# A change to a kernel

A Trainium2 kernel in Tile for eight cores. Each change is traced through the code before it is run; then its result is given, and at the end why.

## The inputs

From the reference program:

~~~python
D_MODEL = 1024
BATCH = 1
SEQ = 256
DEPTH = 2
HEAD_DIM = 64
N_HEADS_A = 4
N_HEADS_B = 6
N_HEADS_C = 6
WIDTH_A = N_HEADS_A * HEAD_DIM
WIDTH_B = N_HEADS_B * HEAD_DIM
WIDTH_C = N_HEADS_C * HEAD_DIM
MIX_WIDTH = WIDTH_A + WIDTH_B + WIDTH_C
DIFF_DIM = HEAD_DIM // 2
ROPE_THETA = 500000.0
ROPE_FRACTION = 4
Q_BLOCK = 128
DILATED_CONFIGS = ((128, 1), (512, 4), (2048, 16))
SW_BLOCK = 64
GRID_W = 64
NA_ROWS_MAX = 8
NA_COLS = 16
D_FF_DENSE = 2816
N_EXPERTS = 8
TOP_K = 2
D_FF_EXPERT = 3584
N_DENSE = (DEPTH + 1) // 2
N_MOE = DEPTH // 2
DEEPNORM_ALPHA = (2 * DEPTH) ** 0.25
DEEPNORM_BETA = (8 * DEPTH) ** -0.25
LN_EPS = 1e-5
NEG = -1e30
kernel_name = 'hybrid_diff_dilated_natten_moe_encoder'
_drawn_inputs = setup_float32
def setup_float32(seed: int = 0) -> dict:
    key = jax.random.key(0)
    ks = jax.random.split(key, 18)
    D = D_MODEL
    f32 = jnp.float32
    def nrm(k, shape, scale):
        return jax.random.normal(k, shape, f32) * scale
    col_scale = np.ones(3 * MIX_WIDTH, np.float32)
    off = 0
    for w in (WIDTH_A, WIDTH_B, WIDTH_C):
        col_scale[off + 2 * w: off + 3 * w] = DEEPNORM_BETA
        off += 3 * w
    return {
        'x': nrm(ks[0], (BATCH, SEQ, D), 1.0),
        'w_in': nrm(ks[1], (DEPTH, D, 3 * MIX_WIDTH), D ** -0.5) * jnp.asarray(col_scale),
        'w_out': nrm(ks[2], (DEPTH, MIX_WIDTH, D), MIX_WIDTH ** -0.5 * DEEPNORM_BETA),
        'beta_mix': 1.0 + nrm(ks[3], (DEPTH, MIX_WIDTH), 0.02),
        'diff_lambda': nrm(ks[4], (DEPTH, 4, DIFF_DIM), 0.1),
        'diff_norm_g': 1.0 + nrm(ks[5], (DEPTH, HEAD_DIM), 0.02),
        'na_rpb': nrm(ks[6], (DEPTH, N_HEADS_C, 2 * NA_ROWS_MAX - 1, 2 * NA_COLS - 1), 0.02),
        'ln1_g': 1.0 + nrm(ks[7], (DEPTH, D), 0.02),
        'ln1_b': nrm(ks[8], (DEPTH, D), 0.02),
        'ln2_g': 1.0 + nrm(ks[9], (DEPTH, D), 0.02),
        'ln2_b': nrm(ks[10], (DEPTH, D), 0.02),
        'ffn_w_gate': nrm(ks[11], (N_DENSE, D, D_FF_DENSE), D ** -0.5),
        'ffn_w_up': nrm(ks[12], (N_DENSE, D, D_FF_DENSE), D ** -0.5),
        'ffn_w_down': nrm(ks[13], (N_DENSE, D_FF_DENSE, D), D_FF_DENSE ** -0.5 * DEEPNORM_BETA),
        'moe_w_router': nrm(ks[14], (N_MOE, D, N_EXPERTS), D ** -0.5),
        'moe_w_gate': nrm(ks[15], (N_MOE, N_EXPERTS, D, D_FF_EXPERT), D ** -0.5),
        'moe_w_up': nrm(ks[16], (N_MOE, N_EXPERTS, D, D_FF_EXPERT), D ** -0.5),
        'moe_w_down': nrm(ks[17], (N_MOE, N_EXPERTS, D_FF_EXPERT, D), D_FF_EXPERT ** -0.5 * DEEPNORM_BETA),
    }
def setup_float32(seed=0):
    import zlib
    import numpy as np
    out = dict(_drawn_inputs(seed))
    spreads = {}
    factors = {'beta_mix': 7.239, 'diff_lambda': 3.895, 'diff_norm_g': 8.0, 'na_rpb': 64.0}
    for name, (base, spread) in spreads.items():
        noise = np.random.default_rng([zlib.crc32(name.encode()), seed]).standard_normal(out[name].shape)
        drawn = base * np.exp(spread * noise) if base else spread * noise
        out[name] = __import__('jax').numpy.asarray(drawn.astype(out[name].dtype))
    for name, factor in factors.items():
        out[name] = (out[name] * factor).astype(out[name].dtype)
    return out
def setup_inputs():
    return {k: jnp.asarray(v).astype(jnp.bfloat16) for k, v in setup_float32(0).items()}
~~~

## The kernel

This version passes the check below. Parts that the changes do not touch are left out, as marked.

~~~python
import math
import numpy as np
import ml_dtypes
import concourse.bass as bass
from concourse import mybir
BF = mybir.dt.bfloat16
F32 = mybir.dt.float32
I32 = mybir.dt.int32
ALU = mybir.AluOpType
AF = mybir.ActivationFunctionType
AX = mybir.AxisListType
ALL = [list(range(8))]
NEG = -1e30
ALPHA = 4 ** 0.25
EPS = 1e-5
GUW = 10752
NMIN = 48
S8 = ("core_a", "core_b", "hbm")
def input_shard_spec():
    return {
        "w_out": (None, S8, None),
        "beta_mix": (None, S8),
        "ffn_w_gate": (None, None, S8),
        "ffn_w_up": (None, None, S8),
        "ffn_w_down": (None, S8, None),
        "moe_w_gate": (None, None, None, S8),
        "moe_w_up": (None, None, None, S8),
        "moe_w_down": (None, None, S8, None),
    }
def _bf(a):
    return np.ascontiguousarray(np.asarray(a, np.float32).astype(ml_dtypes.bfloat16))
def _kind(core):
    return "A" if core < 2 else ("B" if core < 5 else "C")
def _log_table():
    logs = np.log(np.array([1.0, 2.0, 3.0]))
    best = None
    for c in np.linspace(-2, 2, 8001):
        v = (logs + c).astype(np.float32)
        q = v.astype(ml_dtypes.bfloat16).astype(np.float32)
        d = q - v
        err = d.max() - d.min()
        if best is None or err < best[0]:
            best = (err, q)
    return best[1]
# ... lines 45 to 97 left out
    def bits(a):
        return np.ascontiguousarray(a.reshape(8, 128, -1).astype(np.float32)).view(np.uint16)
    tab = np.concatenate([_bf(perm).view(np.uint16), bits(rope), _bf(bias).reshape(8, 128, 512).view(np.uint16), bits(flags)], 2)
    return np.ascontiguousarray(tab).view(np.float32)
def kernel(tc, ins, outs):
    nc = tc.nc
    out = outs[0]
    V, A, G, T = nc.vector, nc.scalar, nc.gpsimd, nc.tensor
# ... lines 106 to 123 left out
    with contextlib.ExitStack() as es:
# ... lines 125 to 133 left out
        def after(dma, marker):
            if marker is not None:
                tc.add_manual_dep(dma.ins, marker.ins.name, mybir.DependencyInfo(
                    mybir.DependencyClass.Sync, mybir.DependencyReason.DATA), reason="prefetch")
        def order(ins, prev):
            tc.add_manual_dep(ins.ins, prev.ins.name, mybir.DependencyInfo(
                mybir.DependencyClass.NoSync, mybir.DependencyReason.SCHED_ONLY), reason="order")
        def bcast(outt, int_, **kw):
            with tc.collective(replica_groups=ALL, shared_outs=[outt], sems=1) as cc:
                (recv,) = cc.sems
                inc = cc.remote_dma_broadcast_einops(outt, int_, remote_sem=recv, **kw)
                cc.wait_inc(recv, inc, acquire=[outt])
        SPD = nc.sync.dma_start
        pid = nc.sync.partition_id()
        ge2 = (pid + 6) // 8
        ge5 = (pid + 3) // 8
        qoff = pid * 128 + ge2 * 512 + ge5 * 768
        st = ge2 * 128 + 256
        chead = (pid - 5) * ge5 * 2
        E = [mg.tile([128, GUW], BF, name=f"E{i}", tag="mg") for i in range(2)]
        wins = [E[i][:, 0:3072].rearrange("p (j k f) -> p j k f", j=3, k=8) for i in range(2)]
        wgF = E[0][:, 3072:5888].rearrange("p (k f) -> p k f", k=8)
        wuF = E[0][:, 5888:8704].rearrange("p (k f) -> p k f", k=8)
        wdF = E[1][:, 3072:6144].rearrange("p (k f) -> p k f", k=3)
        wo = [E[0][:, 8704:9728], E[1][:, 6144:7168]]
        def load_win(l, j):
            return SPD(wins[l][:, j], ins["w_in"][l].rearrange("(k p) f -> p k f", p=128)[:, :, bass.ds(qoff + j * st, 128)])
        x = ins["x"]
        pidV = nc.vector.partition_id()
        AD = nc.scalar.dma_start
        tiny = cp.tile([128, 1], F32, name="tiny")
        V.memset(tiny[:], 0.0)
        def table(fn, marker=None):
            t_ = sm.tile([128, 1], F32, name="tt")
            a_ = A.activation(t_[:], tiny[:], fn)
            after(a_, marker)
            return a_
        tb0 = table(AF.Exp)
        cb = cp.tile([128, 320], BF, name="cb")
        ident, jrev = cb[:, 0:128], cb[:, 128:256]
        selt = cb[:, 256:320].rearrange("p (c m) -> p c m", c=2)
        xtok = sp.tile([128, 2, 1024], BF, name="xtok", tag="rcv")
        SPD(xtok[:, 0, :], x[0, 0:128, :])
        SPD(cb[:], d_cb[:, :])
        SPD(xtok[:, 1, :], x[0, 128:256, :])
        load_win(0, 1)
        load_win(0, 0)
        tabf = sp.tile([128, 848], F32, name="tab")
        d_tab2 = d_tab[bass.ds(pid, 1), :, :].rearrange("o p f -> (o p) f")
        SPD(tabf[:, 0:576], d_tab2[:, 0:576])
        tab = tabf[:].bitcast(BF)
        perm = tab[:, 0:128]
        rope = tabf[:, 64:576].rearrange("p (a f) -> p a f", a=2)
        cbias = tab[:, 1152:1664].rearrange("p (c k) -> p c k", c=2)
        flg = tabf[:, 832:848]
        rt = ins["na_rpb"]
        rpb = [sp.tile([128, 2, 2, 256], BF, name=f"rg{l}") for l in range(2)]
        pidA = nc.scalar.partition_id()
        cheadA = (pidA - 5) * ((pidA + 3) // 8) * 2
        def load_rpb(l, hs, dma=SPD, ch=chead, cs=(0, 1), bs=(0, 1)):
            for h in hs:
                for c in cs:
                    for b in bs:
                        src = bass.AP(rt[0].tensor, (ch + h) * 465 + l * 6 * 465 + (6 - 2 * c + b) * 31 - 48, [[1, 64], [31, 4], [1, 64]])
                        d_ = dma(rpb[l][64 * b:64 * b + 64, h, c, :].rearrange("p (r k) -> p r k", r=4), src)
                        if dma is AD:
                            after(d_, tb0)
            return d_
        load_rpb(0, (0,), AD, cheadA)
        SPD(tabf[:, 576:848], d_tab2[:, 576:848])
        load_win(0, 2)
        load_rpb(0, (1,))
        dl = cp.tile([128, 2, 128], BF, name="dl")
        AD(dl[:], ins["diff_lambda"].rearrange("l a d -> l (a d)").partition_broadcast(128))
        bet = cp.tile([128, 2], BF, name="bet")
        AD(bet[:], ins["beta_mix"].rearrange("l p -> p l"))
        gn = cp.tile([128, 2], BF, name="gn")
        for h in range(2):
            AD(gn[64 * h:64 * h + 64, :], ins["diff_norm_g"].rearrange("l p -> p l"))
        SPD(wo[0], ins["w_out"][0])
        SPD(wgF, ins["ffn_w_gate"][0].rearrange("(k p) f -> p k f", p=128))
        xres_b = sp.tile([128, 256], BF, name="xres_b")
        for q in range(4):
            SPD(xres_b[32 * q:32 * q + 32, :], x[0, bass.ds(pid * 32, 32), 256 * q:256 * q + 256])
        SPD(wuF, ins["ffn_w_up"][0].rearrange("(k p) f -> p k f", p=128))
        selqt = cp.tile([4, 128], BF, name="selqt")
        SPD(selqt[:], d_selq[:, :])
        lnp = sp.tile([4, 4, 2, 256], BF, name="lnp", tag="xa")
        for i, nm in enumerate(("ln1_g", "ln1_b", "ln2_g", "ln2_b")):
            SPD(lnp[:, i], ins[nm].rearrange("l (q f) -> q l f", q=4))
        cf = cp.tile([128, 776], F32, name="cf")
        SPD(cf[:], d_cf[:, :])
        identf, onesb, iota, onesf = cf[:, 0:128], cf[:, 128:256], cf[:, 256:768], cf[:, 768:776]
        SPD(wdF[:, 0:2, :], ins["ffn_w_down"][0, 0:256, :].rearrange("(k p) f -> p k f", p=128))
        SPD(wdF[0:96, 2, :], ins["ffn_w_down"][0, 256:352, :])
        pending = []
        def q_(cost, fn):
            pending.append((cost, fn))
        def issue(budget, marker):
            while pending and pending[0][0] <= budget:
                cost, fn = pending.pop(0)
                budget -= cost
                after(fn(), marker)
        def issue_upto(n, marker):
            while pending and not (len(wgus) == n and pending[0][0] == 1.39 and len(pending) % 6 == 0):
                cost, fn = pending.pop(0)
                after(fn(), marker)
        wr = cp.tile([128, 8, 8], BF, name="wr")
        mb = cp.tile([128, 512], BF, name="mb")
        g2b = cp.tile([128, 2, 128], BF, name="g2b")
        upper, ones_b = mb[:, 0:128], mb[:, 128:256]
        aI = mb[:, 256:512].rearrange("p (i m) -> p i m", i=2)
        wdp = mw.tile([128, 4, 1024], BF, name="wdp")
        wgus = []
        def ld_gu(e, nm, o, h):
            if o == 0 and h == 0:
                w = mg.tile([128, GUW], BF, name="wgu", tag="mg")
                wgus.append(w)
            ks = slice(4 * h, 4 * h + 4)
            wv = wgus[e][:, 0:7680].rearrange("p (k f) -> p k f", k=8)
            d_ = SPD(wv[:, ks, o:o + 448], ins[nm][0, e].rearrange("(k p) f -> p k f", p=128)[:, ks])
            if o and h:
                merges.append((e, lambda wv=wv: G.tensor_copy(wv[:, :, 448:512], wv[:, :, 896:960])))
            return d_
        def ld_dn(e, a, n):
            return SPD(wgus[e][:, 7680:10752].rearrange("p (k f) -> p k f", k=3)[:, a:a + n], ins["moe_w_down"][0, e, a * 128:(a + n) * 128, :].rearrange("(k p) f -> p k f", p=128))
        merges = []
        def merge_upto(e, marker):
            while merges and merges[0][0] <= e:
                m_i = merges.pop(0)[1]()
                after(m_i, marker)
                if "xg" in marks and e > 2:
                    order(m_i, marks["xg"])
        for j in (1, 0, 2):
            q_(1.46, lambda j=j: load_win(1, j))
        q_(0.8, lambda: SPD(wo[1], ins["w_out"][1]))
        for e in range(8):
            for nm, o in (("moe_w_gate", 0), ("moe_w_up", 512)):
                for h in range(2):
                    q_(1.39, lambda e=e, nm=nm, o=o, h=h: ld_gu(e, nm, o, h))
                    if e == 0 and o == 0:
                        for c in range(2):
                            for b in range(2):
                                q_(0.2, lambda h=h, c=c, b=b: load_rpb(1, (h,), cs=(c,), bs=(b,)))
            q_(0.8, lambda e=e: ld_dn(e, 2, 1))
            q_(1.6, lambda e=e: ld_dn(e, 0, 2))
            if e == 2:
                for t in range(2):
                    q_(1.6, lambda t=t: SPD(wdp[64 * t:64 * t + 64], ins["moe_w_down"][0].rearrange("(j two) r d -> two r j d", two=2)[t, 384:448]))
                q_(0.45, lambda: SPD(wr[:], ins["moe_w_router"][0].rearrange("(k p) e -> p k e", p=128)))
                q_(0.36, lambda: SPD(mb[:], d_mb[:, :]))
                for i_, nm in enumerate(("ln2_g", "ln2_b")):
                    q_(0.2, lambda i_=i_, nm=nm: SPD(g2b[:, i_, :], ins[nm][1:2, bass.ds(pid * 128, 128)].rearrange("o d -> (o d)").partition_broadcast(128)))
        zero = cp.tile([128, 128], BF, name="zero")
        zmov = cp.tile([128, 512], BF, name="zmov")
        V.memset(zero[:], 0.0)
        V.memset(zmov[:], 0.0)
        marks = {}
        def warm(n, marker):
            pool_, tg_ = (pm, "m") if marks.get("pb_closed") else (pb, "big")
            wt_ = pool_.tile([128, 512], F32, name="warm", tag=tg_)
            for _ in range(n):
                after(T.matmul(wt_[:], zero[:], zmov[:], start=True, stop=True), marker)
        issue(1.5, None)
        warm(6, None)
        xT = sp.tile([128, 8, 256], BF, name="xT", tag="xc")
        for half in range(2):
            tp = pm.tile([128, 4, 256], BF, name="tp0", tag="m")
            for c in range(2):
                for k in range(4):
                    T.transpose(tp[:, k, c * 128:(c + 1) * 128], xtok[:, c, (half * 4 + k) * 128:(half * 4 + k + 1) * 128], ident)
            mk = V.tensor_copy(xT[:, half * 4:half * 4 + 4, :], tp[:])
            warm(1 + 2 * half, mk)
        nlam, fvec, dfs = [], [], []
        def make_lam(l):
            li = 0.8 - 0.6 * math.exp(-0.3 * l)
            pr = sm.tile([128, 2, 32], F32, name="pr")
            d4 = dl[:, l, :].rearrange("p (a b d) -> p a b d", a=2, b=2)
            V.tensor_tensor(pr[:], d4[:, :, 0, :], d4[:, :, 1, :], op=ALU.mult)
            ss = sm.tile([128, 2], F32, name="ss")
            V.tensor_reduce(ss[:], pr[:], axis=AX.X, op=ALU.add)
            ee = sm.tile([128, 2], F32, name="ee")
            A.activation(ee[:], ss[:], AF.Exp)
            df = cp.tile([128, 1], F32, name=f"df{l}")
            V.scalar_tensor_tensor(df[:], ee[:, 1:2], -li, ee[:, 0:1], op0=ALU.add, op1=ALU.subtract)
            nl = cp.tile([128, 1], F32, name=f"nlam{l}")
            nlam.append(nl)
            dfs.append(df)
        def finish_lam(l, mk):
            li = 0.8 - 0.6 * math.exp(-0.3 * l)
            after(G.tensor_tensor(nlam[l][:], dfs[l][:], flg[:, 0:1], op=ALU.mult), mk)
            t0 = sm.tile([128, 1], F32, name="t0")
            after(G.tensor_scalar(t0[:], gn[:, l:l + 1], 1.0 - li, -1.0, op0=ALU.mult, op1=ALU.add), mk)
            G.tensor_scalar(t0[:], t0[:], flg[:, 0:1], 1.0, op0=ALU.mult, op1=ALU.add)
            fv = cp.tile([128, 1], F32, name=f"fv{l}")
            G.tensor_tensor(fv[:], t0[:], bet[:, l:l + 1], op=ALU.mult)
            fvec.append(fv)
        vx = [sp.tile([128, 2, 2, 65], BF, name=f"vx{i}") for i in range(1)]
        V.memset(vx[0][:, :, :, 64:65], 1.0)
        lnb = sp.tile([128, 4, 2, 256], BF, name="lnb")
        def make_lnb(mk):
            for i in range(4):
                ps = pb.tile([128, 512], F32, name="ps", tag="big")
                after(T.matmul(ps[:], selqt[:], lnp[:, i].rearrange("p a f -> p (a f)"), start=True, stop=True), mk)
                A.copy(lnb[:, i].rearrange("p a f -> p (a f)"), ps[:])
        mhalf = cp.tile([128, 1], F32, name="mhalf")
        V.memset(mhalf[:], -0.5)
        make_lam(0)
        make_lam(1)
        jrevC = sp.tile([128, 128], BF, name="jrevC")
        def attention(l, mov, stat):
            w = wins[l]
            w_out = wo[l]
            qkr = []
            qk = [pm.tile([128, 256], F32, name="qk%d" % i, tag="m") for i in (1, 0)]
            def project(i, ks):
                for k in ks:
                    mm_i = T.matmul(qk[1 - i][:], w[:, i, k, :], mov(k), start=(k == 0), stop=(k == 7))
                return mm_i
            def rotate(i):
                bf = sp.tile([128, 256], BF, name="qkb%d" % i, tag="qkb%d" % i)
                A.copy(bf[:], qk[1 - i][:])
                t1 = sp.tile([128, 256], F32, name="t1", tag="t1%d" % i)
                V.tensor_tensor(t1[:], qk[1 - i][:], rope[:, 0, :], op=ALU.mult)
                rp = pm.tile([128, 256], F32, name="rp", tag="m")
                T.matmul(rp[:], perm, bf[:], start=True, stop=True)
                t2 = sp.tile([128, 256], F32, name="t2", tag="t2%d" % i)
                V.tensor_tensor(t2[:], rp[:], rope[:, 1, :], op=ALU.mult)
                r = sp.tile([128, 256], BF, name="qkr%d" % i, tag="qkr%d" % i)
                (G if l == 0 and i else V).tensor_tensor(r[:], t1[:], t2[:], op=ALU.add)
                qkr.append(r)
                if l == 0 and i == 1:
                    A.activation(jrevC[:], jrev, AF.Copy, scale=flg[:, 2:3])
            first = project(1, range(1))
            project(1, range(1, 8))
            if l:
                project(0, range(5))
                rotate(1)
                project(0, range(5, 8))
            else:
                project(0, range(8))
                rotate(1)
            rotate(0)
            kr, qr = qkr
            def values():
                v_ps = pm.tile([128, 2, 128], F32, name="v_ps", tag="m")
                for c in range(2):
                    for k in range(8):
                        v_i = T.matmul(v_ps[:, c, :], stat(k, c), w[:, 2, k, :], start=(k == 0), stop=(k == 7))
                        if l == 0:
                            order(v_i, marks["s"])
                return v_ps
            if l:
                v_ps = values()
            v_sb = vx[0]
            qm = sp.tile([128, 2, 2, 256], BF, name="qm", tag="qm")
            for m in range(2):
                V.tensor_scalar(qm[:, 0, m, :], qr[:], flg[:, 3 + m:4 + m], None, op0=ALU.mult)
            for m in range(2):
                qm_i = A.activation(qm[:, 1, m, :], qr[:], AF.Copy, scale=flg[:, 5 + m:6 + m])
            if l:
                A.copy(v_sb[:, :, :, 0:64], v_ps[:].rearrange("p c (h d) -> p c h d", h=2))
            else:
                finish_lam(0, qm_i)
                finish_lam(1, qm_i)
            p_sb = [sp.tile([128, 2, 2, 256], BF, name="p_sb%d" % h, tag="p_sb%d" % h) for h in range(2)]
            nmx = [[sm.tile([128, 2], F32, name="nmx%d%d" % (h, m)) for m in range(2)] for h in range(2)]
            small = lambda nm: [sm.tile([128, 2], F32, name=nm + str(h)) for h in range(2)]
            s1, an, rs, s0c, ssq, bas, fac = (small(nm) for nm in ("s1", "an", "rs", "s0c", "ssq", "bas", "fac"))
            pT = sp.tile([128, 2, 2, 2, 256], BF, name="pT", tag="pT")
            osq = [sp.tile([128, 64], F32, name="osq%d" % c, tag="osq%d" % c) for c in range(2)]
            o0 = [sp.tile([128, 2, 64], F32, name="o0%d" % h, tag="t1%d" % h) for h in range(2)]
            ow = [sp.tile([128, 2, 64], F32, name="ow%d" % h, tag="t2%d" % h) for h in range(2)]
            on = sp.tile([128, 2, 2, 64], BF, name="on", tag="on")
            ms_ = tc.manual_schedule(engines={mybir.EngineType.DVE, mybir.EngineType.Activation})
            ms_.__enter__()
            pts = {}
            def score(h, m):
                s_ps = pb.tile([128, 2, 256], F32, name="s_ps", tag="big")
                for c in range(2):
                    T.matmul(s_ps[:, c, :], jrev, cbias[:, c, :], start=True, stop=False)
                    T.matmul(s_ps[:, c, :], jrevC[:], rpb[l][:, h, c, :], start=False, stop=False)
                    marks["s"] = T.matmul(s_ps[:, c, :], qm[:, h, m, c * 128:(c + 1) * 128], kr[:], start=False, stop=True)
                V.tensor_reduce(nmx[h][m][:], s_ps[:], axis=AX.X, op=ALU.max, negate=True)
                if l == 0 and (h, m) == (1, 1):
                    v_ps = values()
                    A.copy(v_sb[:, :, :, 0:64], v_ps[:].rearrange("p c (h d) -> p c h d", h=2))
                for c in range(2):
                    A.activation(p_sb[h][:, m, c, :], s_ps[:, c, :], AF.Exp, bias=nmx[h][m][:, c:c + 1])
            def flip(h, m):
                pts[h, m] = pm.tile([128, 2, 256], BF, name="pt_ps", tag="m")
                for c in range(2):
                    for kc in range(2):
                        T.transpose(pts[h, m][:, kc, c * 128:(c + 1) * 128], p_sb[h][:, m, c, kc * 128:(kc + 1) * 128], ident)
                (A.copy if h else V.tensor_copy)(pT[:, h, m], pts[h, m][:])
            o_l = {}
            def weigh(h, m):
                o_l[h, m] = pb.tile([128, 2, 65], F32, name="o_ps", tag="big")
                for c in range(2):
                    for kc in range(2):
                        mko = T.matmul(o_l[h, m][:, c, :], pT[:, h, m, kc, c * 128:(c + 1) * 128], v_sb[:, kc, h, :], start=(kc == 0), stop=(kc == 1))
                return mko
            def first_map(h):
                V.tensor_scalar(an[h][:], o_l[h, 0][:, :, 64], nlam[l][:], None, op0=ALU.mult)
                V.tensor_copy(s1[h][:], o_l[h, 0][:, :, 64])
                V.scalar_tensor_tensor(s0c[h][:], s1[h][:], flg[:, 1:2], s1[h][:], op0=ALU.mult, op1=ALU.mult)
                (A.copy if h else V.tensor_copy)(o0[h][:], o_l[h, 0][:, :, 0:64])
            def inv(h):
                V.reciprocal(rs[h][:], o_l[h, 1][:, :, 64])
            def amp(h):
                V.tensor_tensor(an[h][:], an[h][:], rs[h][:], op=ALU.mult)
            def mix(h):
                for c in range(2):
                    V.scalar_tensor_tensor(ow[h][:, c, :], o_l[h, 1][:, c, 0:64], an[h][:, c:c + 1], o0[h][:, c, :], op0=ALU.mult, op1=ALU.add)
            def square(h):
                for c in range(2):
                    V.scalar_tensor_tensor(osq[c][:], ow[h][:, c, :], 1.0, ow[h][:, c, :], op0=ALU.mult, op1=ALU.mult, accum_out=ssq[h][:, c:c + 1])
            def norm(h):
                V.scalar_tensor_tensor(bas[h][:], ssq[h][:], flg[:, 8:9], s0c[h][:], op0=ALU.mult, op1=ALU.add)
                if h == 0:
                    G.tensor_tensor(fac[h][:], bas[h][:], mhalf[:].to_broadcast([128, 2]), op=ALU.pow)
                else:
                    V.reciprocal(bas[h][:], bas[h][:])
                    table(AF.Sqrt)
                    A.activation(fac[h][:], bas[h][:], AF.Sqrt)
                    if l:
                        table(AF.Exp)
            def scale_o(h):
                V.tensor_tensor(on[:, :, h, :], ow[h][:], fac[h][:].rearrange("p (c o) -> p c o", o=1).to_broadcast([128, 2, 64]), op=ALU.mult)
# ... lines 463 to 497 left out
            ot_ps = pm.tile([128, 256], BF, name="ot_ps", tag="m")
            for c in range(2):
                T.transpose(ot_ps[:, c * 128:(c + 1) * 128], on[:, c].rearrange("p h d -> p (h d)"), ident)
            oT = sp.tile([128, 256], BF, name="oT", tag="oT")
            V.tensor_scalar(oT[:], ot_ps[:], fvec[l][:], None, op0=ALU.mult)
            ms_.__exit__(None, None, None)
            return first, lambda c, hf, ps: T.matmul(ps, oT[:, c::2], w_out[:, hf * 512:(hf + 1) * 512], start=True, stop=True)
        def rs_ln(proj, xres, gi, nm, npre, pool=None):
            src = sp.tile([128, 2, 1024], BF, name="src", tag="src")
            for hf in range(2):
                for c in range(2):
                    ps = pm.tile([128, 512], F32, name="part", tag="m")
                    pj_i = proj(c, hf, ps[:])
                    mk = (V.tensor_copy if c == 0 else A.copy)(src[:, c, hf * 512:(hf + 1) * 512], ps[:])
            issue(npre, mk)
            if nm != "b":
                warm(3, pj_i)
            if nm == "c":
                router_bias(mk)
            if nm == "b":
                warm(5, mk)
            if nm == "a":
                make_lnb(mk)
            rcv = sp.tile([128, 2, 1024], BF, name="rcv" + nm, tag="rcv")
            with tc.collective(replica_groups=ALL, shared_outs=[rcv[:]], sems=2) as cc:
                incs = [cc.remote_dma_broadcast_einops(rcv[:, :, 512 * i:512 * i + 512], src[:, :, 512 * i:512 * i + 512], remote_sem=cc.sems[i], rearrange="R (S t) c f -> S (R t) c f") for i in range(2)]
                for i in range(2):
                    cc.wait_inc(cc.sems[i], incs[i], acquire=[rcv[:, :, 512 * i:512 * i + 512]])
            stp = pm.tile([128, 2], F32, name="stp", tag="m")
            T.matmul(stp[:], onesb, flg[:, 11:13], start=True, stop=False)
            y = pm.tile([128, 256], F32, name="y", tag="m")
            for q in range(4):
                for c in range(2):
                    mky = T.matmul(y[32 * q:32 * q + 32, :], selt[:, c, :], rcv[:, c, 256 * q:256 * q + 256], start=(c == 0), stop=(c == 1))
            marks["src"] = mk
            warm(4 if nm == "b" else 3, mky)
            z = sp.tile([128, 256], F32, name="z", tag="z")
            st2 = sm.tile([128, 2], F32, name="st2")
            V.scalar_tensor_tensor(z[:], xres[:], ALPHA, y[:], op0=ALU.mult, op1=ALU.add, accum_out=st2[:, 0:1])
            junk = sp.tile([128, 256], F32, name="junk", tag="zg")
            A.activation(junk[:], z[:], AF.Square, accum_out=st2[:, 1:2])
            if nm == "c":
                raw_logits(z)
            T.matmul(stp[:], onesb, st2[:], start=False, stop=True)
            var = sm.tile([128, 1], F32, name="var")
            mean = sm.tile([128, 2], F32, name="mean")
            mk = V.tensor_copy(mean[:], stp[:])
            if nm != "c":
                warm(4 if nm == "a" else 5, mk)
            V.scalar_tensor_tensor(var[:], mean[:, 0:1], mean[:, 0:1], mean[:, 1:2], op0=ALU.mult, op1=ALU.subtract, reverse1=True)
            rstd = sm.tile([128, 1], F32, name="rstd" + nm)
            G.tensor_tensor(rstd[:], var[:], mhalf[:], op=ALU.pow)
            g_, b_ = lnb[:, 2 * (gi % 2), gi // 2, :], lnb[:, 2 * (gi % 2) + 1, gi // 2, :]
            zg = sp.tile([128, 256], F32, name="zg", tag="zg")
            V.scalar_tensor_tensor(zg[:], z[:], mean[:, 0:1], g_, op0=ALU.subtract, op1=ALU.mult)
            xb = (pool or sp).tile([128, 256], BF, name="xb", tag="xb")
            def make_xb(mk):
                after(V.scalar_tensor_tensor(xb[:], zg[:], rstd[:], b_, op0=ALU.mult, op1=ALU.add), mk)
            if nm == "c":
                return xb, mean, rstd, make_xb
            make_xb(None)
            def residual():
                xn = (pool or sp).tile([128, 256], F32, name="xn" + nm, tag="xn" + nm)
                V.scalar_tensor_tensor(xn[:], zg[:], rstd[:], b_, op0=ALU.mult, op1=ALU.add)
                return xn
            return xb, residual
        wrf = cp.tile([128, 8, 8], F32, name="wrf")
        iob = cp.tile([128, 256], BF, name="iob")
        lgb = cp.tile([32, 2, 8], F32, name="lgb")
        def router_bias(mk):
            after(G.tensor_copy(iob[:], iota[:, 0:256]), mk)
            tr = []
            for i in range(2):
                t_ps = pm.tile([128, 2, 128], BF, name="t_ps", tag="m")
                for j in range(2):
                    after(T.transpose(t_ps[:, j, :], lnb[:, i, 1, j * 128:(j + 1) * 128], ident), mk)
                t_ = sp.tile([128, 2, 128], BF, name="trp", tag=("xs", "junk2")[i])
                A.copy(t_[:], t_ps[:])
                tr.append(t_)
            gq = tr[0][:].rearrange("p j (q t) -> p q j t", q=4)[:, :, :, 0:8]
            V.tensor_tensor(wrf[:].rearrange("p (q j) e -> p q j e", j=2), wr[:].rearrange("p (q j) e -> p q j e", j=2), gq, op=ALU.mult)
            warm(3, mk)
            lb = pm.tile([32, 2, 8], F32, name="lb", tag="m")
            for i in range(2):
                for k in range(8):
                    q, j = k // 2, k % 2
                    T.matmul(lb[:, i, :], tr[i][:, j, 32 * q:32 * q + 32], wr[:, k, :], start=(k == 0), stop=(k == 7))
            A.copy(lgb[:], lb[:])
        lgp = []
        def raw_logits(z):
            tf_ps = pm.tile([128, 2, 128], F32, name="tf_ps", tag="m")
            for j in range(2):
                T.transpose(tf_ps[:, j, :], z[:, j * 128:(j + 1) * 128], identf)
            zT = mw.tile([128, 2, 128], F32, name="zT")
            marks["zT"] = V.tensor_copy(zT[:], tf_ps[:])
            lg = pm.tile([32, 8], F32, name="lg", tag="m")
            lgp.append((lg, zT))
        def gather_T(xb, nm, need_stat, npre):
            tp = pm.tile([128, 2, 128], BF, name="tp", tag="m")
            for j in range(2):
                T.transpose(tp[:, j, :], xb[:, j * 128:(j + 1) * 128], ident)
            xs = sp.tile([128, 256], BF, name="xs", tag="xs")
            mk = V.tensor_copy(xs[:].rearrange("p (q j t) -> p j q t", q=4, j=2), tp[:].rearrange("p j (q t) -> p j q t", q=4))
            issue(npre, mk)
            warm(4 if nm == "a" else 3, mk)
            xa = sp.tile([128, 8, 256], BF, name="xa" + nm, tag="xa")
            with tc.collective(replica_groups=ALL, shared_outs=[xa[:]], sems=2) as cc:
                incs = [cc.remote_dma_broadcast_einops(xa[:, :, 128 * i:128 * i + 128], xs[:, 128 * i:128 * i + 128], remote_sem=cc.sems[i], repeat="R p f -> S p R f") for i in range(2)]
                for i in range(2):
                    cc.wait_inc(cc.sems[i], incs[i], acquire=[xa[:, :, 128 * i:128 * i + 128]])
            mov = lambda k: xa[:, :, k * 32:(k + 1) * 32]
            if not need_stat:
                return mov, None
            xc = sp.tile([128, 8, 256], BF, name="xc" + nm, tag="xc")
            xav = xa[:].rearrange("p r (k t) -> p k r t", k=8)
            for i in range(4):
                (A.copy if i == 3 else V.tensor_copy)(xc[:, 2 * i:2 * i + 2, :].rearrange("p k (r t) -> p k r t", r=8), xav[:, 2 * i:2 * i + 2])
            stat = lambda k, c: xc[:, k, c * 128:(c + 1) * 128]
            return mov, stat
        _, proj = attention(0, lambda k: xT[:, k, :], lambda k, c: xT[:, k, c * 128:(c + 1) * 128])
        xres0 = sp.tile([128, 256], F32, name="xres0", tag="xres0")
        G.tensor_copy(xres0[:], xres_b[:])
        xb, res = rs_ln(proj, xres0, 0, "a", 5.3)
        mov, _ = gather_T(xb, "a", False, 7.0)
        xn = res()
        hF = sp.tile([128, 3, 256], BF, name="hF")
        hps = [pm.tile([128, 2, 256], F32, name="hp", tag="m") for _ in range(3)]
        hqs = [pb.tile([128, 2, 256], F32, name="hq", tag="big") for _ in range(3)]
        for half in range(2):
            for fc in range(3):
                n = 128 if fc < 2 else 96
                for wt, hp in ((wgF, hps[fc]), (wuF, hqs[fc])):
                    for k in range(4 * half, 4 * half + 4):
                        T.matmul(hp[0:n, 0, :], wt[:, k, fc * 128:fc * 128 + n], mov(k), start=(k == 0), stop=(k == 7))
        for fc in range(3):
            n = 128 if fc < 2 else 96
            hp, hq = hps[fc], hqs[fc]
            th = sp.tile([128, 256], F32, name="th", tag=("z", "th1")[fc % 2])
            lastsilu = A.activation(th[0:n, :], hp[0:n, 0, :], AF.Silu)
            V.tensor_tensor(hF[0:n, fc, :], th[0:n, :], hq[0:n, 0, :], op=ALU.mult)
        table(AF.Exp, lastsilu)
        def proj_ffn(c, hf, ps):
            for fc in range(3):
                n = 128 if fc < 2 else 96
                T.matmul(ps, hF[0:n, fc, c::2], wdF[0:n, fc, hf * 512:(hf + 1) * 512], start=(fc == 0), stop=(fc == 2))
        xb, res = rs_ln(proj_ffn, xn, 1, "b", 5.0)
        mov, stat = gather_T(xb, "b", True, 15.7)
        xn = res()
        _, proj = attention(1, mov, stat)
        xb, meanc, rstdc, make_xb = rs_ln(proj, xn, 2, "c", 4.0, mw)
        lg, zT = lgp[0]
        for k in range(8):
            q, j = k // 2, k % 2
            T.matmul(lg[:], zT[:, j, 32 * q:32 * q + 32], wrf[:, k, :], start=(k == 0), stop=(k == 7))
        warm(4, marks["zT"])
        lgs = sm.tile([32, 8], F32, name="lgs")
        V.scalar_tensor_tensor(lgs[:], lgb[:, 0, :], meanc[0:32, 0:1], lg[:], op0=ALU.mult, op1=ALU.subtract, reverse1=True)
        mk = V.scalar_tensor_tensor(lgs[:], lgs[:], rstdc[0:32, :], lgb[:, 1, :], op0=ALU.mult, op1=ALU.add)
        make_xb(mk)
        cl = cp.tile([128, 2, 8], F32, name="cl")
        xt1 = mw.tile([128, 2, 1024], BF, name="xt1")
        with tc.collective(replica_groups=ALL, shared_outs=[cl[:], xt1[:]], sems=2) as cc:
            s0, s1 = cc.sems
            i0 = cc.remote_dma_broadcast_einops(cl[:], lgs[:], remote_sem=s0, repeat="R (t c) f -> S (R t) c f", sizes={"c": 2})
            inc = 0
            for q in range(4):
                inc += cc.remote_dma_broadcast_einops(xt1[:, :, 256 * q:256 * q + 256], xb[32 * q:32 * q + 32, :], remote_sem=s1, repeat="R (t c) f -> S (R t) c f", sizes={"c": 2})
            cc.wait_inc(s0, i0, acquire=[cl[:]])
            cc.wait_inc(s1, inc, acquire=[xt1[:]])
        early.close()
        pbs.close()
        marks["pb_closed"] = True
        pg = es.enter_context(tc.psum_pool(name="pg", bufs=1))
        sp = es.enter_context(tc.sbuf_pool(name="moe", bufs=1))
        GU = []
        for i in range(4):
            t = pg.tile([128, 2, 256], F32, name=f"gu{i}")
            GU.append(t)
        def zero_gu(ts, mk):
            for t in ts:
                after(T.matmul(t[:].rearrange("p a f -> p (a f)"), zero[:], mb[:], start=True, stop=True), mk)
        zero_gu(GU, mk)
        m8 = sm.tile([128, 2, 8], F32, name="m8")
        M = sm.tile([128, 2, 8], BF, name="M")
        for c in range(2):
            V.max(m8[:, c, :], cl[:, c, :])
        mk = V.tensor_tensor(M[:], cl[:], m8[:, :, 1:2].to_broadcast([128, 2, 8]), op=ALU.is_ge)
        issue_upto(6, mk)
        warm(2, mk)
        Mc = sm.tile([128, 8], F32, name="Mc")
        V.tensor_tensor(Mc[:], M[:, 0, :], M[:, 1, :], op=ALU.add)
        Eb = sm.tile([128, 16], BF, name="Eb")
        V.memset(Eb[:], 0.0)
        eb_i = V.tensor_tensor_scan(Eb[:, 1:9], onesf[:, 0:8], Mc[:], 0.0, op0=ALU.mult, op1=ALU.add)
        nm1 = sm.tile([128, 2], F32, name="nm1")
        after(V.tensor_scalar(nm1[:], m8[:, :, 0], -1.0, None, op0=ALU.mult), eb_i)
        ca = sm.tile([128, 2, 8], F32, name="ca")
        for c in range(2):
            ex_i = A.activation(ca[:, c, :], cl[:, c, :], AF.Exp, bias=nm1[:, c:c + 1])
        table(AF.Silu, ex_i)
        pos = pm.tile([128, 2, 8], F32, name="pos", tag="m")
        cnt = pm.tile([128, 16], F32, name="cnt", tag="m")
        T.matmul(cnt[:, 0:8], ones_b, Eb[:, 0:8], start=True, stop=True)
        T.matmul(cnt[:, 8:16], ones_b, M[:, 0, :], start=True, stop=False)
        T.matmul(cnt[:, 8:16], ones_b, M[:, 1, :], start=False, stop=True)
        T.matmul(pos[:].rearrange("p c e -> p (c e)"), upper, M[:].rearrange("p c e -> p (c e)"), start=True, stop=False)
        T.matmul(pos[:, 0, :], ones_b, Eb[:, 0:8], start=False, stop=False)
        T.matmul(pos[:, 1, :], ones_b, Eb[:, 0:8], start=False, stop=False)
        T.matmul(pos[:, 1, :], ones_b, M[:, 0, :], start=False, stop=True)
        pm1 = sm.tile([128, 2, 8], F32, name="pm1")
        mkp = V.scalar_tensor_tensor(pm1[:], pos[:], 1.0, M[:], op0=ALU.add, op1=ALU.mult)
        ci = sp.tile([1, 16], I32, name="ci")
        V.tensor_scalar(ci[:, 8:16], cnt[0:1, 8:16], float(NMIN), 256.0, op0=ALU.max, op1=ALU.min)
        V.tensor_scalar(ci[:, 0:8], cnt[0:1, 0:8], 0.0, 512.0, op0=ALU.max, op1=ALU.min)
        warm(4, mkp)
        hl = sm.tile([128, 2, 2, 2], F32, name="hl")
        ph, pl = hl[:, 0, 0, :], hl[:, 0, 1, :]
        V.tensor_reduce(ph, pm1[:], axis=AX.X, op=ALU.max)
        V.tensor_reduce(pl, pm1[:], axis=AX.X, op=ALU.add)
        V.tensor_tensor(pl, pl, ph, op=ALU.subtract)
        P = sp.tile([128, 2, 512], BF, name="P", tag="obP")
        P2 = sp.tile([128, 2, 512], BF, name="P2")
        for sh in range(2):
            hs = slice(sh * 256, sh * 256 + 256)
            if sh:
                G.tensor_scalar(hl[:, 1], hl[:, 0], 256.0, None, op0=ALU.subtract)
            for c in range(2):
                V.tensor_scalar(P2[:, c, hs], iob[:], hl[:, sh, 1, c:c + 1], None, op0=ALU.is_equal)
                V.tensor_scalar(P[:, c, hs], iob[:], hl[:, sh, 0, c:c + 1], None, op0=ALU.is_equal)
            marks["P%d" % sh] = V.tensor_tensor(P[:, :, hs], P[:, :, hs], P2[:, :, hs], op=ALU.add)
        xgp = sp.tile([128, 8, 768], BF, name="xgp", tag="xgp")
        Y = [pm.tile([128, 2, 256], F32, name="yacc", tag="m") for _ in range(4)]
        def gather(sh, kps):
            for kp in kps:
                gp = Y[kp]
                for kk in range(2):
                    k = 2 * kp + kk
                    for c in range(2):
                        marks["gu"] = T.matmul(gp[:, kk, :], xt1[:, c, k * 128:(k + 1) * 128], P[:, c, sh * 256:sh * 256 + 256], start=(c == 0), stop=(c == 1))
                cp_i = (V.tensor_copy if kp % 2 == 0 else A.copy)(xgp[:, 2 * kp:2 * kp + 2, sh * 256:sh * 256 + 256], gp[:])
                if kp % 2 == 0:
                    order(cp_i, marks["P1"])
        gather(0, range(4))
        gather(1, range(4))
        merge_upto(0, marks["P0"])
        after(G.memset(xgp[:, :, 512:768], 0.0), marks["P0"])
        merge_upto(2, marks["P0"])
        PGT = sp.tile([128, 4, 2, 128], BF, name="PGT")
        gs = sp.tile([128, 4], F32, name="gs")
        ghb = sp.tile([128, 2, 2], BF, name="ghb")
        xr = cp.tile([128, 2, 128], F32, name="xr")
        def gates(mk):
            after(V.tensor_tensor(ca[:], ca[:], M[:], op=ALU.mult), mk)
            gh = sm.tile([128, 2], F32, name="gh")
            den = sm.tile([128, 2], F32, name="den")
            gj = sm.tile([128, 8], F32, name="gj")
            for c in range(2):
                V.scalar_tensor_tensor(gj[:], pm1[:, c, :], ph[:, c:c + 1], ca[:, c, :], op0=ALU.is_equal, op1=ALU.mult, accum_out=gh[:, c:c + 1])
            V.tensor_reduce(den[:], ca[:], axis=AX.X, op=ALU.add)
            V.reciprocal(den[:], den[:])
            V.tensor_tensor(gh[:], gh[:], den[:], op=ALU.mult)
            V.tensor_copy(ghb[:, :, 0], gh[:])
            V.tensor_scalar(ghb[:, :, 1], gh[:], -2.0, 1.0, op0=ALU.mult, op1=ALU.add)
            xt1v = xt1[:, :, bass.ds(pidV * 128, 128)]
            after(V.tensor_scalar(xr[:], xt1v, ALPHA, None, op0=ALU.mult), mk)
            after(V.tensor_scalar(g2b[:, 0, :], g2b[:, 0, :], 32.0, None, op0=ALU.mult), mk)
        def regs(ap, eng, lo, hi):
            return nc.values_load_multi_w_load_instructions(
                ap, engines=[eng], min_val=lo, max_val=hi,
                skip_runtime_bounds_check_because="clamped to this range on the vector engine")[1]
        ET = mybir.EngineType
        nP = regs(ci[0:1, 8:16], ET.PE, 1, 256)
        oA = regs(ci[0:1, 0:8], ET.Activation, 0, 512)
        oV = regs(ci[0:1, 0:8], ET.DVE, 0, 512)
        oG = regs(ci[0:1, 0:8], ET.Pool, 0, 512)
        ypk = sp.tile([128, 8, 768], BF, name="ypk")
        h_all = [sp.tile([128, 4, 256], BF, name=f"h{i}") for i in range(2)]
        for i in range(2):
            after(G.memset(h_all[i][64 - 64 * i:128 - 64 * i, 3, :], 0.0), marks["P0"])
        yp_last = [None]
        xgs = {0: xgp}
        def make_xg(e):
            if e < 8 and e not in xgs:
                xgs[e] = sp.tile([128, 8, 256], BF, name="xgs", tag="xgs%d" % (e % 3))
                if e <= 1:
                    V.tensor_copy(xgs[e][:], xgp[:, :, bass.ds(oV[e], 256)])
                else:
                    marks["xg"] = G.tensor_copy(xgs[e][:], xgp[:, :, bass.ds(oG[e], 256)])
        def gate_up(e):
            w = wgus[e]
            xg = xgs[e]
# ... lines 789 to 793 left out
            for pr in range(2):
# ... lines 795 to 802 left out
                sg = sp.tile([128, 2, 256], F32, name="sg", tag="sg%d" % pr)
# ... lines 804 to 844 left out
        rya = [sp.tile([128, 8, 256], BF, name=f"rya{i}", tag=("xgs0", "xgs1")[i]) for i in range(2)]
# ... lines 846 to 850 left out
        pgt_ps = pm.tile([128, 4, 2, 128], BF, name="pgt_ps", tag="m")
        gs_ps = pm.tile([128, 4], F32, name="gs_ps", tag="m")
# ... lines 853 to 862 left out
        ys = sp.tile([128, 4, 128], BF, name="ys")
        for i in range(4):
            acc = pm.tile([128, 128], F32, name="acc", tag="m")
# ... lines 866 to 871 left out
        f_ps = [pm.tile([128, 128], F32, name="f_ps", tag="m") for _ in range(2)]
        zf = sp.tile([128, 2, 128], F32, name="zf")
        zq = sp.tile([128, 2, 128], F32, name="zq")
        stf = sp.tile([128, 2, 2], F32, name="stf")
# ... lines 876 to 883 left out
        sta = sp.tile([128, 8, 4], F32, name="sta")
        bcast(sta[:], stf[:].rearrange("p a c -> p (a c)"), repeat="R p f -> S p R f")
        sts = sp.tile([128, 4], F32, name="sts")
        V.tensor_reduce(sts[:], sta[:].rearrange("p r f -> p f r"), axis=AX.X, op=ALU.add)
        fmean = sp.tile([128, 2], F32, name="fmean")
        A.mul(fmean[:], sts[:, 0:2], 1.0 / 1024)
        m2 = sp.tile([128, 2], F32, name="m2")
        V.scalar_tensor_tensor(m2[:], sts[:, 0:2], -1.0 / 1024, sts[:, 0:2], op0=ALU.mult, op1=ALU.mult)
        V.scalar_tensor_tensor(m2[:], sts[:, 2:4], 1024.0 * EPS, m2[:], op0=ALU.add, op1=ALU.add)
        rstd = sp.tile([128, 2], F32, name="frstd")
        rc_i = V.reciprocal(m2[:], m2[:])
        A.activation(rstd[:], m2[:], AF.Sqrt)
        fs = sp.tile([128, 2, 128], BF, name="fs")
# ... lines 897 to 900 left out
        fa = sp.tile([128, 2, 8, 128], BF, name="fa", tag="xgs2")
# ... lines 902 to 909 left out
~~~

## The check

Each version is built for the chip and then run in the instruction-level simulator with its race detector on. The run must end, and the outputs must be finite and agree with the reference within bounds. A version can fail by a data race, a semaphore race, a deadlock, NaN or inf, wrong values, a read of memory that it has not written, or a refusal by the build. The simulator fills memory that was never written with NaN and refuses most reads of bytes that still belong to an earlier tile. Tile gives a tile its slot at its first write; tiles of one tag take their slots in the order in which the code first writes them, while other ready work may be reordered; a deadlock over slots is found when the kernel is built. The race detector takes semaphore waits and drains, with what follows from them, as order. Queue order serves between TensorE's matmuls and transposes, except in the row-tile case below; on another engine it does not order a compute instruction's write after an earlier compute instruction's read, whatever the distance. It also counts as data races, when nothing orders them, two engines on one PSUM bank and 32-partition quadrant, reads included; two matmuls from different row tiles of one tiling mode into one bank and quadrant; and two Pool instructions in which different Q7 cores both read or both write the same 16 partitions, the cores being counted from each operand's start partition. A wait on an engine's compute instruction covers its earlier compute instructions. Most reads of SBUF or PSUM bytes last written under another tensor's name are refused, padding included.

## Change 1, to the kernel above

~~~diff
--- before.py
+++ after.py
@@ -640,7 +640,7 @@
             for fc in range(3):
                 n = 128 if fc < 2 else 96
                 T.matmul(ps, hF[0:n, fc, c::2], wdF[0:n, fc, hf * 512:(hf + 1) * 512], start=(fc == 0), stop=(fc == 2))
-        xb, res = rs_ln(proj_ffn, xn, 1, "b", 5.0)
+        xb, res = rs_ln(proj_ffn, xn, 1, "b", 4.2)
         mov, stat = gather_T(xb, "b", True, 15.7)
         xn = res()
         _, proj = attention(1, mov, stat)
~~~

### Trace

1. The diff has one hunk. The argument `npre` of `rs_ln(proj_ffn, xn, 1, "b", ...)` goes from 5.0 to 4.2. It reaches `issue(npre, mk)`, which pops weight-load DMAs off `pending`. No buffer, bank, semaphore or shape is named directly, but each later `issue` starts from the list this one leaves.

2. Queue order, from the `q_` lines: three of 1.46 (`load_win(1, j)`), then 0.8 (`wo[1]`). Expert 0 follows: 1.39, four 0.2, 1.39, four 0.2, 1.39, 1.39, 0.8, 1.6. Experts 1 and 2 are each four 1.39, 0.8, 1.6. After expert 2 come 1.6, 1.6 (`wdp`), 0.45 (`wr`), 0.36 (`mb`), 0.2, 0.2 (`g2b`), then expert 3.

3. Calls before the change, with `while pending and pending[0][0] <= budget`:
 - `issue(1.5, None)` pops one 1.46.
 - "a" in `rs_ln`, 5.3: 1.46, 1.46, 0.8, 1.39 leave 0.19, and the next 0.2 stops it.
 - "a" in `gather_T`, 7.0: 0.8 of rpb, 1.39, 0.8 of rpb, 1.39, 1.39, 0.8 leave 0.43, and 1.6 stops it.

4. The changed call. At 5.0: 1.6, 1.39, 1.39 leave 0.62. At 4.2: 1.6 leaves 2.6, 1.39 leaves 1.21, and the next 1.39 stops it. One load, expert 1's gate half h=1, moves to the next call.

5. Does the moved load itself harm anything? `ld_gu` with o=0, h=1 uses `wgus[1]`, made by the h=0 entry already popped. Order inside the list is unchanged, so tag "mg" is first written in the same sequence. Expert 1's weights are read only in the MoE part. This closes.

6. `gather_T(xb, "b", True, 15.7)`. Before: 1.39 twice, 0.8, 1.6, then 5.56, 0.8, 1.6 leave 2.56; the first `wdp` 1.6 leaves 0.96. After: three 1.39 leave 11.53; 0.8 and 1.6 leave 9.13; 5.56 leaves 3.57; 0.8 and 1.6 leave 1.17, so the first `wdp` is not popped. Both `wdp` loads remain.

7. `rs_ln(proj, xn, 2, "c", 4.0, mw)`. Before: 1.6, 0.45, 0.36, 0.2, 0.2 leave 1.19, so `wr`, `mb` and `g2b` all go. After: 1.6 and 1.6 leave 0.8; 0.45 leaves 0.35; the next is 0.36, which exceeds 0.35. Rounding in the last digits cannot cover 0.01. So `SPD(mb[:], d_mb[:, :])` and both `g2b` loads stay pending.

8. Is `wr` present for its reader? `router_bias(mk)` runs after `issue(npre, mk)` in the same call, and reads `wr` in `wrf` and in `lb`. `wr` was popped with 0.35 left, so this reader is served.

9. Is `mb` written before its first reader? After `rs_ln` "c" the code runs the `lg` matmuls, `warm(4, ...)`, the `lgs` arithmetic, `make_xb` and the collective; none calls `issue`. Then `zero_gu(GU, mk)` traces `T.matmul(..., zero[:], mb[:], start=True, stop=True)` four times. The next drain of the list, `issue_upto(6, mk)`, comes only after the `M` computation, later in program order. Thus the only write of `mb` follows these four reads. `mb` has no memset; its other names `upper`, `ones_b`, `aI` are views of the same tile.

10. Could a dependency put the later DMA ahead of those matmuls? Program order makes the DMA a write after a read, so tracked dependencies hold it behind the matmuls. The zero stationary operand does not make the read harmless: 512 bf16 columns on 128 partitions of never-written SBUF are read, and NaN fill would also spoil the product. The suspicion is followed to failure.

11. Remaining places. `g2b` is read in `gates`, after `issue_upto`. `wdp` was popped before. `issue_upto(6, ...)` meets 0.36, 0.2, 0.2 first, then experts 3 to 5, and halts at the same list length as before. The other `mb` users, `ones_b` and `upper` in `cnt` and `pos`, come after that call. These close.

12. Parts of `attention` around the schedule, `down` and `gate_up` are left out; the printed budgets account for every entry up to expert 5 without them.

13. Weighing: one fault, independent of schedule. The four `zero_gu` matmuls read `mb` before anything writes it. The forecast is a read of memory never written; a NaN or a build-time complaint over the unplaced tile are the lesser alternatives.

Verdict before the run: it reads memory that it has not written, or goes out of bounds (chance of passing: 4 in 100).

### Result

The version read memory that it had not written, or went out of bounds.

~~~text
concourse.bass_interp.WorkerFailure: Worker process crashed during simulation: 1 (exit code 1), 2 (exit code 1), 5 (exit code 1), 7 (exit code 1), 8 (exit code 1)
Worker 1 raised RuntimeError: Attempt to read data for sbuf tensor mb_175 (id: 23) accessed memory that's uninitialized
(The other workers' errors are in this exception's `raised`, and on stderr.)
~~~

## Trying a fix

Steps 7 and 9 found this fault: the message's `mb_175` is the tile `mb`, which `zero_gu(GU, mk)` reads. A repair can get its load popped before then; passing the 0.8 taken from "b" to the next `issue`, 15.7 to 16.5, keeps the 4.2.

~~~diff
--- before.py
+++ after.py
@@ -642,5 +642,5 @@
                 T.matmul(ps, hF[0:n, fc, c::2], wdF[0:n, fc, hf * 512:(hf + 1) * 512], start=(fc == 0), stop=(fc == 2))
         xb, res = rs_ln(proj_ffn, xn, 1, "b", 4.2)
-        mov, stat = gather_T(xb, "b", True, 15.7)
+        mov, stat = gather_T(xb, "b", True, 16.5)
         xn = res()
         _, proj = attention(1, mov, stat)
~~~

The costs up to expert 2's last load sum to 14.53, so 16.5 leaves 1.97; the first `wdp` load fits and 0.37 stops the second. The "c" call then starts from the list of the passing kernel and pops `mb` and `g2b`. The only difference left is expert 1's gate half, issued one call later with its tile already placed. A race hidden by the uninitialized read is possible but unlikely. Chance of passing: 95 in 100.

The patched version passed the check.

The run confirms that, with 4.2 kept, 16.5 in `gather_T` gets `mb` loaded before `zero_gu`; nothing else was patched, and the patched version was not run on a chip. The patch cures the fault: the load now really precedes the read. It gives up none of the change and adds one queued load to the `gather_T` call, the first `wdp`. Another place, not run, is the "c" call: 4.0 raised to 4.8 covers the 4.41 of `wdp`, `wr`, `mb` and `g2b`.

## Why change 1 failed

The rule is the checker's, on unwritten memory: most reads of bytes that nothing has written are refused, so a tile whose only write is its load needs that load traced before the first line that reads it, and a load still in `pending` has not been traced at all. In the kernel before the change, nothing but the budgets of the single calls protected these lines: 5.0 let the "c" call finish with 1.19 left, `mb` included.

On a chip the matmul multiplies leftover SBUF bytes by `zero`; finite ones give 0, while NaN or inf patterns would spoil `GU`. Which applies is not settled.

The trace in hindsight. Steps 6, 7 and 9 decided it, and they hold. Step 12 ("the printed budgets account for every entry") leaned on lines left out inside `attention`, which could have held a further `issue`; the message shows that no such call loaded the tile in time. The result also settles the doubt of step 13 between a refused read and NaN. The patched version passed, so the first fault hid no second one that the check finds.

To carry over. When a budget that paces a queue of prefetch loads changes, rerun the queue through every later call, and check that each tile's load is still popped before the first line that reads it, even a reader that multiplies by zero.
